# Transformer block with differential attention, Fourier mixing and product-key experts

A Trainium2 kernel in raw Bass, and a series of changes to it. Each change is traced through the code, then its result is given.

The kernel runs one transformer block over five row blocks of 128, with each engine following its own instruction stream and semaphores ordering them. Phase 1 streams weight chunks through a three-slot ring, fills eight PSUM banks in a fixed job order and builds the attention and Fourier inputs. Phase 2 merges, normalises and transposes into `h2T`. It then runs product-key retrieval in the block order `ORDER`, while Pool, ACT, DVE and PE build dense gates for the four sample blocks in quads of four rows, and SP stores them through `gbuf` to `gates_d`. Finally `h2T` is split into `hT_hi` and `hT_lo`, and SP, ACT, DVE and PE loop over expert groups, with the prompt block served by gathered rows.

## The inputs

The reference program's inputs, by name, type and shape:

~~~text
x_prompt: float32 [1, 128, 1024]
x_sample: float32 [1, 512, 1024]
cache_k: float32 [1, 1, 128, 4, 128]
cache_v: float32 [1, 1, 128, 4, 128]
c: float32 [1, 1024]
c_ctx: float32 [1024]
w_mod: float32 [1, 1024, 6144]
b_mod: float32 [1, 6144]
norm1_g: float32 [1, 1024]
w_in: float32 [1, 1024, 2048]
lam_q1: float32 [1, 64]
lam_k1: float32 [1, 64]
lam_q2: float32 [1, 64]
lam_k2: float32 [1, 64]
subln_g: float32 [1, 128]
w_fourier: float32 [1, 4, 128, 128]
w_out: float32 [1, 1024, 1024]
norm2_g: float32 [1, 1024]
w_query: float32 [1, 1024, 2048]
sub_keys: float32 [1, 8, 2, 128, 128]
expert_u: float32 [1, 16384, 1024]
expert_v: float32 [1, 16384, 1024]
final_g: float32 [1024]
~~~

## The kernel

This version passes the check below. Parts that the changes do not touch are left out, as marked.

~~~python
import math
from contextlib import ExitStack
import numpy as np
import concourse.bass as bass
from concourse import mybir
ds = bass.ds
P = 128
D = 1024
KD = D // P
NBLK = 5
NSMP = 4
H = 4
DH = 64
NC = 512
MOD_CH = 12
IN_CH = 4
OUT_CH = 2
KEYS_S = 640
PH = 8
TOPK = 16
NKEY = 128
SLOTS = PH * TOPK
LAM_INIT = 0.8 - 0.6 * math.exp(-0.3 * 0)
EPS = 1e-6
NEG = -3.0e38
WRING = 3
NB1 = NKEY
GRP = 4
NGRP = NB1 // GRP
TS = NSMP * P
ROWS = 8
RR = 4
ORDER = (1, 2, 3, 4, 0)
QUAD = 4
QUADS = P // QUAD
PARTS = 8
PART = QUADS // PARTS
# ... lines 38 to 63 left out
    def query(b, g):
        return [(("query", b, g), "act"), (("score", b, g), "dve")]
# ... lines 66 to 74 left out
    def __init__(self, jobs, nbanks):
        self.pos = {name: n for n, (name, _) in enumerate(jobs)}
        self.who = [w for _, w in jobs]
        self.nbanks = nbanks
        self.total = len(jobs)
    def emptied(self, n):
        return self.who[n], sum(w == self.who[n] for w in self.who[:n + 1])
    def count(self, who):
        return sum(w == who for w in self.who)
def program(nc, xall, condT, w_mod, b_mod, norm1_g, w_in, lam4, subln_g, w_fourier, w_out, norm2_g,
# ... lines 85 to 87 left out
    ALU, ACT, AX = mybir.AluOpType, mybir.ActivationFunctionType, mybir.AxisListType
    B1, B2 = Banks(_phase1_jobs(), 8), Banks(_phase2_jobs(), 4)
    ctx = ExitStack()
    with ctx:
        def sb(name, shape, dt=f32):
            return ctx.enter_context(nc.sbuf_tensor(name, shape, dt))
        def sem(name):
            return ctx.enter_context(nc.semaphore(name))
# ... lines 96 to 115 left out
        ARENA = 51200
        arena = sb("arena", [P, WO])
        with nc.sbuf_tensor("arena_w", [P, ARENA - WO], f32) as arena_w:
            pass
        def cutout(lo, n, rows=slice(0, P)):
            return arena[rows, lo:lo + n] if lo < WO else arena_w[rows, lo - WO:lo - WO + n]
        X = cutout(XO, 5120).rearrange("p (b d) -> p b d", b=NBLK)
        F = cutout(XO, 2560).rearrange("p (b n) -> p b n", b=NBLK)
# ... lines 124 to 128 left out
        HT = cutout(BO, 5120).rearrange("p (k t) -> p k t", k=KD)
# ... lines 130 to 134 left out
        M = cutout(MO, 6144).rearrange("p (c w d) -> p c w d", c=2, w=3)
# ... lines 136 to 160 left out
        XF = cutout(MO, 5120).rearrange("p (b d) -> p b d", b=NBLK)
# ... lines 162 to 179 left out
        V = creg[:, 5632:8704].rearrange("p (b n) -> p b n", b=6)
# ... lines 181 to 187 left out
        wf = creg[:, 14848:15360].rearrange("p (g n) -> p g n", g=4)
        x1_d = nc.dram_tensor("x1_scratch", (NBLK * P, D), f32, kind="Internal").ap()
        gates_d = nc.dram_tensor("gates_scratch", (NB1, P, TS), f32, kind="Internal").ap()
        ps = ctx.enter_context(nc.psum_tensor("ps", [P, 8, NC], f32))
        s_x = sem("s_x"); s_cond = sem("s_cond"); s_const = sem("s_const"); s_bmod = sem("s_bmod")
        s_gbc = sem("s_gbc"); s_kc = sem("s_kc"); s_vc = sem("s_vc"); s_rope = sem("s_rope")
        s_dft = sem("s_dft"); s_wf = sem("s_wf"); s_wq = sem("s_wq"); s_keys = sem("s_keys"); s_fing = sem("s_fing")
        s_chunk = [sem(f"s_chunk{i}") for i in range(WRING)]
        s_chunk_used = sem("s_chunk_used")
        s_xr = [sem(f"s_xr{b}") for b in range(NBLK)]
        s_out = sem("s_out")
        s_set = sem("s_set"); s_exps = sem("s_exps"); s_sil = sem("s_sil")
        s_lamsum = sem("s_lamsum"); s_lamexp = sem("s_lamexp"); s_lam = sem("s_lam")
        s_fill1 = sem("s_fill1"); s_act1 = sem("s_act1"); s_dve1 = sem("s_dve1")
        s_rows = sem("s_rows"); s_bc = sem("s_bc")
        s_sq1 = sem("s_sq1"); s_var1 = sem("s_var1"); s_rstd1 = sem("s_rstd1"); s_h1 = sem("s_h1"); s_mod2 = sem("s_mod2")
        s_head = sem("s_head")
        s_scores = sem("s_scores"); s_amax = sem("s_amax"); s_exp = sem("s_exp"); s_w = sem("s_w")
        s_wT = sem("s_wT"); s_wTc = sem("s_wTc"); s_pv = sem("s_pv"); s_asq = sem("s_asq"); s_avar = sem("s_avar")
        s_arstd = sem("s_arstd"); s_att = sem("s_att"); s_attT = sem("s_attT"); s_mix = sem("s_mix")
        s_fill2 = sem("s_fill2"); s_act2 = sem("s_act2"); s_dve2 = sem("s_dve2")
        s_x1 = sem("s_x1"); s_sq2 = sem("s_sq2"); s_var2 = sem("s_var2"); s_rstd2 = sem("s_rstd2"); s_h2 = sem("s_h2")
        s_top = sem("s_top"); s_gexp = sem("s_gexp"); s_idx = sem("s_idx"); s_gate = sem("s_gate")
        s_staged = sem("s_staged"); s_ix = sem("s_ix")
        s_spill = sem("s_spill"); s_xf = sem("s_xf"); s_wq7 = sem("s_wq7")
        s_sel = sem("s_sel"); s_selT = sem("s_selT"); s_diff = sem("s_diff"); s_dsq = sem("s_dsq"); s_lhs1 = sem("s_lhs1"); s_rhs1 = sem("s_rhs1")
        s_gq = sem("s_gq"); s_gev = sem("s_gev"); s_gout = sem("s_gout")
        s_hThi = sem("s_hThi"); s_hTlo = sem("s_hTlo"); s_acc0 = sem("s_acc0")
        s_uin = [sem(f"s_uin{i}") for i in range(2)]
        s_vin = [sem(f"s_vin{i}") for i in range(2)]
        s_gin = [sem(f"s_gin{i}") for i in range(4)]
        s_uhi = sem("s_uhi"); s_ulo = sem("s_ulo"); s_vhi = sem("s_vhi"); s_vlo = sem("s_vlo")
        s_a = sem("s_a"); s_ge = sem("s_ge"); s_c = sem("s_c"); s_chi = sem("s_chi"); s_clo = sem("s_clo")
        s_vb = sem("s_vb"); s_flush = sem("s_flush")
        s_row = [sem(f"s_row{i}") for i in range(RR)]
        s_used = sem("s_used"); s_gelu = sem("s_gelu"); s_coef = sem("s_coef")
        s_x2 = sem("s_x2"); s_sq3 = sem("s_sq3"); s_var3 = sem("s_var3"); s_rstd3 = sem("s_rstd3"); s_y = sem("s_y")
        s_step = sem("s_step"); s_accfree = sem("s_accfree"); s_setp = sem("s_setp")
        DFT_C = MOD_CH + IN_CH
        OUT_C = DFT_C + 1
        CHUNKS = OUT_C + OUT_CH
        IN_ORDER = {"k": 0, "q": 1, "v": 2, "f": 3}
        IN_COL = {"q": 0, "k": 1, "v": 2, "f": 3}
        w_mod_v = w_mod.rearrange("(k p) n -> p k n", p=P)
        w_in_v = w_in.rearrange("(k p) n -> p k n", p=P)
        w_out_v = w_out.rearrange("(k p) n -> p k n", p=P)
        dftS = chunk[:, DFT_C % WRING].rearrange("p (m s) n -> p m s n", m=2)
        w_query_v = w_query.rearrange("(k p) n -> p k n", p=P)
        UNITS = [(b, h) for b in range(NBLK) for h in range(H)]
        def seq(u):
            return 1 if u[0] else 0
        block = ctx.enter_context(nc.Block())
        @block.sync
        def _(sp):
            sp.dma_start(X, xall.rearrange("(b p) d -> p b d", p=P)).then_inc(s_x, 16)
            for i in range(CHUNKS):
                if i >= WRING:
                    sp.wait_ge(s_chunk_used, i - WRING + 1)
                if i < MOD_CH:
                    src = w_mod_v[:, :, i * NC:(i + 1) * NC]
                elif i < DFT_C:
                    c = [IN_COL[x] for x in ("k", "q", "v", "f")][i - MOD_CH]
                    src = w_in_v[:, :, c * NC:(c + 1) * NC]
                elif i == DFT_C:
                    src = dft_seq_d
                else:
                    c = i - OUT_C
                    src = w_out_v[:, :, c * NC:(c + 1) * NC]
                sp.dma_start(chunk[:, i % WRING], src).then_inc(s_chunk[i % WRING], 16)
                if i == WRING:
                    sp.wait_ge(s_h1, NBLK)
                    sp.dma_start(dftC, dft_ch_d).then_inc(s_dft, 16)
                    sp.dma_start(wf, w_fourier).then_inc(s_dft, 16)
            sp.wait_ge(s_wT, len(UNITS))
            for b in range(NBLK):
                sp.dma_start(X[:, b], xall[b * P:(b + 1) * P, :]).then_inc(s_xr[b], 16)
            sp.wait_ge(s_mix, NBLK)
            sp.wait_ge(s_out, 32)
            sp.dma_start(wq, w_query_v[:, 0:7, :]).then_inc(s_wq, 16)
            sp.wait_ge(s_x1, 2 * NBLK)
            sp.dma_start(x1_d.rearrange("(b p) d -> p b d", p=P), X).then_inc(s_spill, 16)
            sp.wait_ge(s_fill2, B2.pos[("h2T", NBLK - 1, 1)] + 1)
            sp.dma_start(wq7, w_query_v[:, 7, :]).then_inc(s_wq7, 16)
            sp.dma_start(keys, keysT).then_inc(s_keys, 16)
            def load_u(n, r):
                sp.dma_start(U_in[:, r], expert_uT[ds(n, 1)].rearrange("a p k n -> (a p) k n") if not isinstance(n, int)
                             else expert_uT[n]).then_inc(s_uin[r], 16)
            def load_v(n, r):
                sp.dma_start(V_in[:, r], expert_v[ds(n * P, P), :] if not isinstance(n, int)
                             else expert_v[n * P:(n + 1) * P, :]).then_inc(s_vin[r], 16)
            def load_gates(n, j):
                sp.dma_start(gate_in[:, j], gates_d[ds(n, 1)].rearrange("a p t -> (a p) t") if not isinstance(n, int)
                             else gates_d[n]).then_inc(s_gin[j], 16)
            for b in range(1, NBLK):
                if b == NBLK - 1:
                    sp.wait_ge(s_fill2, B2.total)
                    for j in range(2):
                        load_u(j, j)
                sp.wait_ge(s_gev, QUADS * b)
                sp.dma_start(gates_d[:, :, (b - 1) * P:b * P].rearrange("i p t -> p i t"), gbuf).then_inc(s_gout, 16)
            sp.wait_ge(s_gout, 16 * NSMP)
            for j in range(2):
                load_v(j, j)
                load_gates(j, j)
            for j in range(2, GRP):
                sp.wait_ge(s_ulo, j - 1)
                load_u(j, j % 2)
                sp.wait_ge(s_vlo, j - 1)
                load_v(j, j % 2)
                load_gates(j, j)
            with sp.Fori(1, NGRP) as i:
                for j in range(GRP):
                    n = i * GRP + j
                    sp.wait_ge(s_ulo, n - 1)
                    load_u(n, j % 2)
                    sp.wait_ge(s_vlo, n - 1)
                    load_v(n, j % 2)
                    sp.wait_ge(s_c, n - 3)
                    load_gates(n, j)
            sp.dma_start(fing, final_g.unsqueeze(0).broadcast_to([P, D])).then_inc(s_fing, 16)
            sp.wait_ge(s_hTlo, 1)
            sp.dma_start(XF, x1_d.rearrange("(b p) d -> p b d", p=P)).then_inc(s_xf, 16)
            for b in range(NBLK):
# ... lines 311 to 314 left out
        def _(pool):
# ... lines 316 to 319 left out
            def spread_mod(j):
                pool.wait_ge(s_rows, j + 1)
                part, half = j // 2, j % 2
                cols = slice(half * NC, (half + 1) * NC)
                for c in range(2):
                    if part < 2:
                        dst = M1[:, c, 1 - part, cols]
                    else:
                        dst = G2[:, c, cols] if part == 5 else M[:, c, {2: G1, 3: SH2, 4: SC2}[part], cols]
                    pool.partition_broadcast(dst, rows[32 * c:32 * c + 1, j % 2, :], P).then_inc(s_bc, 1)
            for j in range(4):
                spread_mod(j)
# ... lines 332 to 338 left out
            for b in range(NBLK):
                pool.wait_ge(s_avar, b + 1)
                pool.tensor_tensor(ss4[:, 1, :], ss4[:, 0, :], powe[:, 0:H], ALU.pow).then_inc(s_arstd, 1)
            for b in range(NBLK):
                pool.wait_ge(s_var2, b + 1)
                pool.tensor_tensor(rstd[:, b:b + 1], ss[:, b:b + 1], powe[:, 0:1], ALU.pow).then_inc(s_rstd2, 1)
            for b in range(1, NBLK):
                pool.wait_ge(s_selT, b)
                for p in range(QUADS):
# ... lines 348 to 350 left out
                    pool.tensor_tensor(lhs1[q % LR], iota[:, :].unsqueeze(1).broadcast_to([P, QUAD, NKEY]),
                                       selT[:, b % 2, 1, p * QUAD:(p + 1) * QUAD].unsqueeze(2).broadcast_to([P, QUAD, NKEY]),
                                       ALU.subtract).then_inc(s_diff, 1)
            def fetch(table, i, t, first, base):
                st = i * (ROWS // 2) + t
# ... lines 356 to 368 left out
            pool.wait_ge(s_idx, 1)
            pool.wait_ge(s_fill2, B2.total)
            for t in range(ROWS // 2):
                fetch(expert_u, 0, t, t < 2, 0)
# ... lines 373 to 382 left out
        def _(act):
            act.dma_start(cond[:, :, :], condT).then_inc(s_cond, 16)
            act.dma_start(bmod, b_mod).then_inc(s_bmod, 16)
            act.dma_start(ident[:, :], ident_d).then_inc(s_const, 16)
            act.dma_start(lamv[:, :, :], lam4.unsqueeze(0).broadcast_to([P, 4, DH])).then_inc(s_const, 16)
            act.dma_start(gsub[:, :], subln_g.unsqueeze(1)).then_inc(s_const, 16)
            act.dma_start(gbc[:, 0, :], norm1_g.unsqueeze(0).broadcast_to([P, D])).then_inc(s_gbc, 16)
# ... lines 390 to 392 left out
            def emptied1():
                return s_act1
            act.wait_ge(s_cond, 16)
            act.wait_ge(s_set, 1)
            act.activation(sil[:, :, 0:2], cond[:, :, :], ACT.Exp, scale=-1.0).then_inc(s_exps, 1)
            act.wait_ge(s_lamsum, 1)
            act.activation(lam[:, 2:4], lam[:, 0:2], ACT.Exp).then_inc(s_lamexp, 1)
            act.wait_ge(s_x, 16)
            for b in range(NBLK):
                if b:
                    act.wait_ge(s_sq1, b)
                act.activation(junk, X[:, b], ACT.Square, accum_out=ss[:, b:b + 1]).then_inc(s_sq1, 1)
            def bank1(*name):
                i = B1.pos[name]
                act.wait_ge(s_fill1, i + 1)
                return ps[:, i % 8, :]
            for j in range(MOD_CH):
                src = bank1("mod", j)
                if j >= 2:
                    act.wait_ge(s_bc, 2 * (j - 1))
                act.copy(rows[0:33, j % 2, :], src[0:33, :]).then_inc(s_rows, 1)
                act.wait_ge(s_rows, j + 1)
                act.nop().then_inc(s_act1, 1)
            def heads_out(name, dst):
                act.copy(dst, bank1(*name).rearrange("p (h t) -> p h t", h=H)).then_inc(s_act1, 1)
            act.wait_ge(s_mod2, 1)
            act.wait_ge(s_h1, NBLK)
            act.dma_start(ropec[:, 0], cos_d).then_inc(s_rope, 16)
            act.dma_start(ropec[:, 1], sin_d).then_inc(s_rope, 16)
            act.dma_start(V[:, 1, :], cache_v).then_inc(s_vc, 16)
            heads_out(("keyT", "cache"), kT[:, :, P:2 * P])
            for b in range(NBLK):
                for half in range(2):
                    src = bank1("hT", b, half).rearrange("p (k t) -> p k t", k=4)
                    act.copy(HT[:, 4 * half:4 * half + 4, b * P:(b + 1) * P], src).then_inc(s_act1, 1)
            for ci, c in enumerate(("k", "q")):
                for b in range(NBLK):
                    if b == 0:
                        if ci:
                            act.wait_ge(s_fill1, B1.pos[("headT", "k", NBLK - 1)] + 1)
                            act.wait_ge(s_out, 16)
                        act.copy(heads[:, 0, :], bank1("z", c, 0)).then_inc(s_act1, 1)
                        if ci == 0:
                            act.wait_ge(s_act1, B1.emptied(B1.pos[("z", "k", 0)])[1])
                            act.dma_start(state_k, heads[:, 0, :]).then_inc(s_out, 16)
                    else:
# ... lines 439 to 443 left out
            for b in range(NBLK):
                vb = 0 if b == 0 else b + 1
                act.copy(V[:, vb, :], bank1("z", "v", b)).then_inc(s_act1, 1)
                if b == 0:
                    act.wait_ge(s_act1, B1.emptied(B1.pos[("z", "v", 0)])[1])
                    act.dma_start(state_v, V[:, 0, :]).then_inc(s_out, 16)
            for b in range(NBLK):
                act.copy(F[:, b, :], bank1("z", "f", b)).then_inc(s_act1, 1)
            act.copy(fold[:, 0], bank1("fold", 0).rearrange("p (g n) -> p g n", g=4)).then_inc(s_act1, 1)
            units = [(s, g) for s in range(2) for g in range(4)]
            def mix_out(u):
                s, g = u
                src = bank1("fmix", s, g)
                if s == 0:
                    act.copy(mixT[:, 4 + g, 0:P], src[:, 0:P]).then_inc(s_act1, 1)
                else:
                    act.copy(mixT[:, 4 + g, P:NBLK * P], src).then_inc(s_act1, 1)
            for i, u in enumerate(units):
                w = NC if u[0] else P
                src = bank1("fcos", *u)
                act.copy(fstage[:, i % 2, 0, 0:w], src[:, 0:w]).then_inc(s_act1, 1)
                if i:
                    mix_out(units[i - 1])
            mix_out(units[-1])
            def keys_of(b):
                return P if b == 0 else KEYS_S // 2
            def exps(i):
                b, h = UNITS[i]
                for m in range(2):
                    act.wait_ge(s_scores, 2 * i + m + 1)
                    act.wait_ge(s_amax, i + 1)
                    if i >= 1:
                        act.wait_ge(s_w, i)
                    n_ = keys_of(b)
                    src = ps[:, 2 * m:2 * m + (1 if b == 0 else 2), 0:n_]
                    dst = probs[:, m, 0:(1 if b == 0 else 2) * n_].rearrange("p (z n) -> p z n", n=n_)
                    act.activation(dst, src, ACT.Exp, bias=amax[:, i % 2, m:m + 1], scale=DH ** -0.5,
                                   accum_out=asum[:, i % 2, m:m + 1]).then_inc(s_exp, 1)
            def weights_out(i):
                b, h = UNITS[i]
                act.wait_ge(s_wT, i + 1)
                if i >= 2:
                    act.wait_ge(s_pv, i - 1)
                if b == 0:
                    act.copy(WtT[:, i % 2, 0, :], ps[:, 4, 0:P]).then_inc(s_wTc, 1)
                else:
                    act.copy(WtT[:, i % 2, 0:4, :], ps[:, 4, :].rearrange("p (s n) -> p s n", s=4))
                    act.copy(WtT[:, i % 2, 4, :], ps[:, 5, 0:P]).then_inc(s_wTc, 1)
            def att_squares(b):
                act.wait_ge(s_pv, H * (b + 1))
                if b:
                    act.wait_ge(s_attT, b)
                for h in range(H):
                    ins = act.activation(att[:, h * P:(h + 1) * P], ps[:, 6, h * P:(h + 1) * P], ACT.Square,
                                         accum_out=ss4[:, 0, h:h + 1])
                ins.then_inc(s_asq, 1)
            def att_out(b):
                act.wait_ge(s_attT, b + 1)
                act.activation(mixT[:, 0:4, b * P:(b + 1) * P], ps[:, 7, :].rearrange("p (h t) -> p h t", h=H),
                               ACT.Copy, scale=lam[:, 7:8]).then_inc(s_mix, 1)
            act.wait_ge(s_lam, 1)
            for i in range(len(UNITS) + 1):
# ... lines 506 to 517 left out
            def bank2(*name):
                i = B2.pos[name]
                act.wait_ge(s_fill2, i + 1)
                return ps[:, i % 4, :]
            act.wait_ge(s_h2, NBLK)
            for b in range(NBLK):
                for half in range(2):
                    src = bank2("h2T", b, half).rearrange("p (k t) -> p k t", k=4)
                    act.copy(h2T[:, 4 * half:4 * half + 4, b * P:(b + 1) * P], src).then_inc(s_act2, 1)
            def one_hot(q):
                act.wait_ge(s_diff, q + 1)
                act.activation(lhs1[q % LR], lhs1[q % LR], ACT.Square).then_inc(s_dsq, 1)
                act.wait_ge(s_dsq, q + 1)
                act.activation(lhs1[q % LR], lhs1[q % LR], ACT.Relu, bias=1.0, scale=-1.0).then_inc(s_lhs1, 1)
            def dense_gates(b, part):
                for p in range(part * PART, (part + 1) * PART):
                    q = (b - 1) * QUADS + p
                    act.wait_ge(s_gq, q + 1)
                    act.copy(gbuf[:, :, p * QUAD:(p + 1) * QUAD],
                             ps[:, 4 + q % 4, :].rearrange("p (t n) -> p n t", t=QUAD)).then_inc(s_gev, 1)
                    if p + LR - 1 < QUADS:
                        one_hot(q + LR - 1)
            def query_out(b, g):
                act.copy(qTq, bank2("query", b, g).rearrange("p (g t) -> p g t", g=4)).then_inc(s_act2, 1)
            def sel_out(b):
                act.copy(selT[:, b % 2], bank2("selT", b)[:, 0:3 * P].rearrange("p (w t) -> p w t", w=3)).then_inc(s_act2, 1)
                act.wait_ge(s_act2, B2.emptied(B2.pos[("selT", b)])[1])
                act.nop().then_inc(s_selT, 1)
                for p in range(LR - 1):
                    one_hot((b - 1) * QUADS + p)
            act.wait_ge(s_spill, 16)
            query_out(ORDER[0], 0)
            query_out(ORDER[0], 1)
            for n, b in enumerate(ORDER):
                if n:
                    sel_out(n)
                if n >= 2:
                    act.wait_ge(s_gout, 16 * (n - 1))
                ahead = [(b, 2), (b, 3)] + ([(ORDER[n + 1], 0), (ORDER[n + 1], 1)] if n + 1 < NBLK else [])
                for part in range(PARTS):
                    if part % 2 and part // 2 < len(ahead):
                        query_out(*ahead[part // 2])
                    if part == PARTS - 3 and n + 1 == NBLK:
                        act.wait_ge(s_fill2, B2.total)
                        act.copy(hT_hi[:, :, :], h2T[:, :, P:]).then_inc(s_hThi, 1)
                    if part == PARTS - 2:
                        act.wait_ge(s_top, n + 1)
                        act.activation(top[:, :, :], top[:, :, :], ACT.Exp).then_inc(s_gexp, 1)
                    if n:
                        dense_gates(n, part)
            def split_u(n, r, k, first):
                act.wait_ge(s_uin[r], k)
                if not first:
                    act.wait_ge(s_a, n - 1)
                act.copy(U_hi[:, r], U_in[:, r]).then_inc(s_uhi, 1)
            def experts(i, first, last):
                for j in range(GRP):
                    n = i * GRP + j
                    if not (last and j == GRP - 1):
                        split_u(n + 1, (j + 1) % 2, 16 * (i * 2 + (j + 1) // 2 + 1), first and j == 0)
                    act.wait_ge(s_vin[j % 2], 16 * (i * 2 + j // 2 + 1))
                    if not first:
                        act.wait_ge(s_vb, 8 * i)
                    act.copy(V_hi[:, j], V_in[:, j % 2]).then_inc(s_vhi, 1)
                    act.wait_ge(s_a, n + 1)
                    if not (first and j < 2):
                        act.wait_ge(s_clo, n - 1)
                    act.activation(act_t[:, j % 2], ps[:, j % 2, :], ACT.Gelu).then_inc(s_ge, 1)
                    act.wait_ge(s_c, n + 1)
                    act.copy(C_hi[:, j], act_t[:, j % 2]).then_inc(s_chi, 1)
            split_u(0, 0, 16, True)
            experts(0, True, False)
# ... lines 590 to 600 left out
        def _(dve):
            steps = [0]
            def link(ins):
                steps[0] += 1
                ins.then_inc(s_step, 1)
                dve.wait_ge(s_step, steps[0])
# ... lines 607 to 639 left out
            dve.nop().then_inc(s_mod2, 1)
            def bank1(*name):
                i = B1.pos[name]
                dve.wait_ge(s_fill1, i + 1)
                return ps[:, i % 8, :]
# ... lines 645 to 670 left out
            for c in ("k", "q"):
                for b in range(1, NBLK):
# ... lines 673 to 675 left out
                    count += 1
            dve.tensor_copy(fold[:, 1], bank1("fold", 1).rearrange("p (g n) -> p g n", g=4)).then_inc(s_dve1, 1)
            units = [(s, g) for s in range(2) for g in range(4)]
            for i, u in enumerate(units):
# ... lines 680 to 685 left out
            def neg_max(i):
                b, h = UNITS[i]
                dve.wait_ge(s_scores, 2 * i + 2)
                if i >= 2:
                    dve.wait_ge(s_exp, 2 * (i - 1))
                z, n_ = (1, P) if b == 0 else (2, KEYS_S // 2)
                src = ps[:, 0:4, :].rearrange("p (m z) n -> p m z n", m=2)[:, :, 0:z, 0:n_]
                link(dve.tensor_reduce(amax[:, i % 2, :], src, AX.XY, ALU.max, negate=True))
                dve.tensor_scalar(amax[:, i % 2, :], amax[:, i % 2, :], DH ** -0.5, None, ALU.mult).then_inc(s_amax, 1)
            def combine(i):
                b, h = UNITS[i]
                n_ = P if b == 0 else KEYS_S
                dve.wait_ge(s_exp, 2 * i + 2)
                link(dve.reciprocal(asum[:, i % 2, :], asum[:, i % 2, :]))
                dve.tensor_tensor(asum[:, i % 2, 1:2], asum[:, i % 2, 1:2], lam[:, 5:6], ALU.mult)
                if i >= 2:
                    dve.wait_ge(s_wT, i - 1)
                link(dve.tensor_scalar(Wt[:, i % 2, 0:n_], probs[:, 0, 0:n_], asum[:, i % 2, 0:1], None, ALU.mult))
                dve.scalar_tensor_tensor(out=Wt[:, i % 2, 0:n_], in0=probs[:, 1, 0:n_], scalar=asum[:, i % 2, 1:2],
                                         in1=Wt[:, i % 2, 0:n_], op0=ALU.mult, op1=ALU.add).then_inc(s_w, 1)
            def att_norm(b):
                dve.wait_ge(s_asq, b + 1)
                dve.tensor_scalar(ss4[:, 0, :], ss4[:, 0, :], 1.0 / P, EPS, ALU.mult, ALU.add).then_inc(s_avar, 1)
                dve.wait_ge(s_arstd, b + 1)
                dve.tensor_tensor(att.rearrange("p (h e) -> p h e", h=H), ps[:, 6, :].rearrange("p (h e) -> p h e", h=H),
                                  ss4[:, 1, :].unsqueeze(2).broadcast_to([P, H, P]), ALU.mult).then_inc(s_att, 1)
# ... lines 712 to 719 left out
            def bank2(*name):
                i = B2.pos[name]
                dve.wait_ge(s_fill2, i + 1)
                return ps[:, i % 4, :]
            for b in range(NBLK):
                c = min(b, 1)
                dve.wait_ge(s_xr[b], 16)
                for half in range(2):
                    cols = slice(half * NC, (half + 1) * NC)
                    src = bank2("merge", b, half)
                    dve.tensor_tensor(H2[:, b, cols], src, M[:, c, G1, cols], ALU.mult).then_inc(s_dve2, 1)
                    dve.wait_ge(s_dve2, B2.emptied(B2.pos[("merge", b, half)])[1])
                    dve.tensor_tensor(X[:, b, cols], X[:, b, cols], H2[:, b, cols], ALU.add).then_inc(s_x1, 1)
            for b in range(NBLK):
# ... lines 734 to 740 left out
            def note(ins):
                steps[0] += 1
                ins.then_inc(s_step, 1)
                return steps[0]
# ... lines 745 to 786 left out
            def select(n):
                b = ORDER[n]
                link(dve.tensor_copy(gsum[:, 1, :], top[:, :, 0]))
                dve.tensor_tensor(top[:, :, :], top[:, :, :],
                                  gsum[:, 1, :].unsqueeze(2).broadcast_to([P, PH, TOPK]),
                                  ALU.subtract).then_inc(s_top, 1)
                link(dve.tensor_copy(idxf.rearrange("p h w j -> p (h w j)"), besti[:, :, :, :].rearrange("p h w j -> p (h w j)")))
                link(dve.tensor_scalar(posb[:, :, :], pos[:, :, :], 4, None, ALU.logical_shift_right))
                link(dve.tensor_scalar(pos[:, :, :], pos[:, :, :], 15, None, ALU.bitwise_and))
                if n:
                    dve.wait_ge(s_fill2, B2.pos[("selT", n)] + 1)
                for w, source in ((0, posb), (1, pos)):
                    link(dve.tensor_copy(posf[:, :], source[:, :, :].rearrange("p h j -> p (h j)")))
# ... lines 800 to 807 left out
            def gate_weights(n):
                b = ORDER[n]
                dve.wait_ge(s_gexp, n + 1)
                link(dve.tensor_reduce(gsum[:, 0, :], top[:, :, :], AX.X, ALU.add))
                link(dve.reciprocal(gsum[:, 0, :], gsum[:, 0, :]))
                dve.tensor_tensor(gates[:, min(b, 1), :].rearrange("p (h j) -> p h j", h=PH), top[:, :, :],
                                  gsum[:, 0, :].unsqueeze(2).broadcast_to([P, PH, TOPK]), ALU.mult).then_inc(s_gate, 1)
            def gate_rows(b, part):
                if part == 0:
                    dve.wait_ge(s_selT, b)
                for p in range(part * PART, (part + 1) * PART):
                    q = (b - 1) * QUADS + p
                    if q >= RR1:
                        dve.wait_ge(s_gq, q - RR1 + 1)
                    for t in range(QUAD):
                        at = p * QUAD + t
                        ins = dve.tensor_scalar(rhs1[q % RR1][:, t, :], iota[:, :], selT[:, b % 2, 0, at:at + 1],
                                                selT[:, b % 2, 2, at:at + 1], ALU.is_equal, ALU.mult)
                    ins.then_inc(s_rhs1, 1)
            dve.wait_ge(s_out, 32)
            dve.wait_ge(s_spill, 16)
            for n, b in enumerate(ORDER):
                for g in range(4):
                    key_tops(b, g)
                    if n and g:
                        gate_rows(n, 2 * g - 2)
                    dve.wait_ge(s_step, steps[0])
                    pair_tops(g)
                    if n and g:
                        gate_rows(n, 2 * g - 1)
                dve.wait_ge(s_step, steps[0])
                select(n)
                if n:
                    gate_rows(n, PARTS - 2)
                    gate_rows(n, PARTS - 1)
                if n + 1 == NBLK:
                    dve.wait_ge(s_hThi, 1)
                    dve.tensor_tensor(hT_lo[:, :, :], h2T[:, :, P:], hT_hi[:, :, :].bitcast(f32),
                                      ALU.subtract).then_inc(s_hTlo, 1)
                gate_weights(n)
            def split_u(n, r, first):
                dve.wait_ge(s_uhi, n + 1)
                dve.tensor_tensor(U_lo[:, r], U_in[:, r], U_hi[:, r].bitcast(f32), ALU.subtract).then_inc(s_ulo, 1)
            def experts(i, first, last, prompt_row):
                for j in range(GRP):
                    n = i * GRP + j
                    if not (last and j == GRP - 1):
                        split_u(n + 1, (j + 1) % 2, False)
                    dve.wait_ge(s_vhi, n + 1)
                    dve.tensor_tensor(V_lo[:, j], V_in[:, j % 2], V_hi[:, j].bitcast(f32), ALU.subtract).then_inc(s_vlo, 1)
                    dve.wait_ge(s_gin[j], 16 * (i + 1))
                    dve.wait_ge(s_ge, n + 1)
                    dve.tensor_tensor(act_t[:, j % 2], act_t[:, j % 2], gate_in[:, j], ALU.mult).then_inc(s_c, 1)
                    dve.wait_ge(s_chi, n + 1)
                    dve.tensor_tensor(C_lo[:, j], act_t[:, j % 2], C_hi[:, j].bitcast(f32), ALU.subtract).then_inc(s_clo, 1)
                for q in range(8):
                    prompt_row(i, q)
                    dve.wait_ge(s_vb, 8 * i + q + 1)
                    part = acc[:, q // 2, (q % 2) * NC:(q % 2 + 1) * NC]
                    dve.tensor_tensor(part, part, ps[:, 4 + q % 4, :], ALU.add).then_inc(s_flush, 1)
            def dot_row(i, q):
                r = q % RR
                dve.wait_ge(s_row[r], 16 * (2 * i + q // RR + 1))
                at = i * ROWS + q
                dst = dots[:, at:at + 1] if isinstance(at, int) else dots[:, ds(at, 1)]
                dve.scalar_tensor_tensor(out=rowr[:, r, :], in0=rowr[:, r, :], scalar=1.0, in1=H2[:, 0],
                                         op0=ALU.mult, op1=ALU.mult, accum_out=dst).then_inc(s_used, 1)
            def add_row(i, q):
                r = q % RR
                dve.wait_ge(s_row[r], 16 * (2 * i + q // RR + 1))
                dve.wait_ge(s_used, i * ROWS + q)
                at = (i - NGRP // 2) * ROWS + q
                c = coef[:, at:at + 1] if isinstance(at, int) else coef[:, ds(at, 1)]
                dve.scalar_tensor_tensor(out=acc0, in0=rowr[:, r, :], scalar=c, in1=acc0,
                                         op0=ALU.mult, op1=ALU.add).then_inc(s_used, 1)
            split_u(0, 0, True)
            dve.wait_ge(s_gate, NBLK)
            dve.wait_ge(s_gq, QUADS * NSMP)
            dve.memset(cutout(XO, 5120), 0.0).then_inc(s_acc0, 1)
            dve.wait_ge(s_acc0, 1)
# ... lines 888 to 911 left out
        def _(pe):
            def bank1(*name):
                i = B1.pos[name]
                if i >= 8:
                    who, n = B1.emptied(i - 8)
                    pe.wait_ge(s_act1 if who == "act" else s_dve1, n)
                return ps[:, i % 8, :]
            def chunk_ready(i):
                pe.wait_ge(s_chunk[i % WRING], 16 * (i // WRING + 1))
            pe.wait_ge(s_sil, 1)
            pe.wait_ge(s_set, 1)
# ... lines 923 to 945 left out
            def z(c, b):
                i = MOD_CH + IN_ORDER[c]
                out = bank1("z", c, b)
                if b == 0:
                    chunk_ready(i)
                pe.wait_ge(s_act1, B1.emptied(B1.pos[("hT", b, 1)])[1])
                for k in range(KD):
                    last = nc.tensor.matmul(out, HT[:, k, b * P:(b + 1) * P], chunk[:, i % WRING, k, :],
# ... lines 954 to 958 left out
            def headT(c, b):
                out = bank1("headT", c, b)
                who, n = B1.emptied(B1.pos[("z", c, b)])
                pe.wait_ge(s_act1 if who == "act" else s_dve1, n)
                for h in range(H):
                    last = nc.tensor.transpose(out[:, h * P:(h + 1) * P], heads[:, b % 2, h * P:(h + 1) * P], ident[:, :])
                last.then_inc(s_fill1, 1)
# ... lines 966 to 976 left out
            for m in range(2):
                nc.tensor.matmul(bank1("fold", m), dftC[:, 2 * m, :], wf, start=True, stop=True).then_inc(s_fill1, 1)
            units = [(s, g) for s in range(2) for g in range(4)]
            def fourier_pos(u):
                s, g = u
                for m, name in enumerate(("fcos", "fsin")):
                    out = bank1(name, s, g)
                    fcols = slice(g * P, (g + 1) * P)
                    if s == 0:
                        last = nc.tensor.matmul(out[:, 0:P], F[:, 0, fcols], dftC[:, m, :], start=True, stop=True)
                    else:
                        for b in range(NSMP):
                            last = nc.tensor.matmul(out, F[:, 1 + b, fcols], dftS[:, m, b, :], start=(b == 0), stop=(b == NSMP - 1))
                    last.then_inc(s_fill1, 1)
            def fourier_ch(u):
                s, g = u
                i = units.index(u)
                w = NC if s else P
                out = bank1("fmix", s, g)
                pe.wait_ge(s_act1, B1.emptied(B1.pos[("fcos", s, g)])[1])
                pe.wait_ge(s_dve1, B1.emptied(B1.pos[("fsin", s, g)])[1])
                nc.tensor.matmul(out[:, 0:w], fold[:, 0, g, :], fstage[:, i % 2, 0, 0:w], start=True, stop=False)
                nc.tensor.matmul(out[:, 0:w], fold[:, 1, g, :], fstage[:, i % 2, 1, 0:w], start=False, stop=True).then_inc(s_fill1, 1)
# ... lines 1000 to 1044 left out
            def attT(b):
                pe.wait_ge(s_att, b + 1)
                if b:
                    pe.wait_ge(s_mix, b)
                for h in range(H):
                    last = nc.tensor.transpose(ps[:, 7, h * P:(h + 1) * P], att[:, h * P:(h + 1) * P], ident[:, :])
                last.then_inc(s_attT, 1)
# ... lines 1052 to 1059 left out
            def bank2(*name):
                i = B2.pos[name]
                if i >= 4:
                    who, n = B2.emptied(i - 4)
                    pe.wait_ge(s_act2 if who == "act" else s_dve2, n)
                return ps[:, i % 4, :]
# ... lines 1066 to 1101 left out
            def selT_fill(b):
                pe.wait_ge(s_gate, b)
                out = bank2("selT", b)
                for w, src in enumerate((sel[:, 0, :], sel[:, 1, :], gates[:, 1, :])):
                    last = nc.tensor.transpose(out[:, w * P:(w + 1) * P], src, ident[:, :])
                last.then_inc(s_fill2, 1)
            def dense_gates(b, part):
                for p in range(part * PART, (part + 1) * PART):
                    q = (b - 1) * QUADS + p
                    pe.wait_ge(s_lhs1, q + 1)
                    pe.wait_ge(s_rhs1, q + 1)
                    if q >= 4:
                        pe.wait_ge(s_gev, q - 3)
                    for t in range(QUAD):
                        last = nc.tensor.matmul(ps[:, 4 + q % 4, t * P:(t + 1) * P], lhs1[q % LR][:, t, :],
                                                rhs1[q % RR1][:, t, :], start=True, stop=True)
                    last.then_inc(s_gq, 1)
# ... lines 1119 to 1136 left out
            def products3(out, hi, lo, rhi, rlo, start, stop):
                nc.tensor.matmul(out, hi, rhi, start=start, stop=False)
                nc.tensor.matmul(out, hi, rlo, start=False, stop=False)
                return nc.tensor.matmul(out, lo, rhi, start=False, stop=stop)
# ... lines 1141 to 1180 left out
    def dft(n):
        a = 2 * np.pi * ((np.arange(n)[:, None] * np.arange(n)[None, :]) % n) / n
        return np.cos(a) / np.sqrt(n), np.sin(a) / np.sqrt(n)
# ... lines 1184 to 1188 left out
def kernel(**inputs):
# ... lines 1190 to 1209 left out
    args = [nc.dram_tensor(f"in_{k}", v.shape, f32, kind="ExternalInput").ap() for k, v in arrays.items()]
    outs = {"y": (NBLK * P, D), "state_k": (P, NC), "state_v": (P, NC)}
    args += [nc.dram_tensor(f"out_{k}", s, f32, kind="ExternalOutput").ap() for k, s in outs.items()]
# ... lines 1213 to 1218 left out
~~~

## The check

Each version is built for the chip and then run in the instruction-level simulator with its race detector on. The run must end, and the outputs must be finite and agree with the reference within bounds. A version can fail by a data race (a PSUM bank conflict among them), a semaphore race, a deadlock, NaN or inf, wrong values, a read of memory that it has not written, or a refusal by the build. The simulator fills memory that was never written with NaN and refuses most reads of bytes that still belong to an earlier tile.

## Change 1, to the kernel above

~~~diff
--- before.py
+++ after.py
@@ -557,14 +557,14 @@
                 for part in range(PARTS):
                     if part % 2 and part // 2 < len(ahead):
                         query_out(*ahead[part // 2])
-                    if part == PARTS - 3 and n + 1 == NBLK:
-                        act.wait_ge(s_fill2, B2.total)
-                        act.copy(hT_hi[:, :, :], h2T[:, :, P:]).then_inc(s_hThi, 1)
                     if part == PARTS - 2:
                         act.wait_ge(s_top, n + 1)
                         act.activation(top[:, :, :], top[:, :, :], ACT.Exp).then_inc(s_gexp, 1)
                     if n:
                         dense_gates(n, part)
+                if n + 1 == NBLK:
+                    act.wait_ge(s_fill2, B2.total)
+                    act.copy(hT_hi[:, :, :], h2T[:, :, P:]).then_inc(s_hThi, 1)
             def split_u(n, r, k, first):
                 act.wait_ge(s_uin[r], k)
                 if not first:
~~~

The change moves ACT's copy of `h2T` into `hT_hi`, with its `s_fill2` wait and `s_hThi` increment, from part `PARTS - 3` of the last block to after the part loop. Two things are to be checked: whether ACT's remaining `dense_gates` parts can finish while DVE waits on `s_hThi`, and whether `h2T` and the bytes of `hT_hi` are free of other use at the later point.

In the last block `n` is 4 and the quads are 96 to 127. ACT waits on `s_gq` at `q + 1` for each, and PE's quad needs `s_lhs1`, `s_rhs1` and an older `s_gev`. DVE issues `gate_rows` parts 0 to 5 in its `g` loop, then `select(n)`, then parts 6 and 7, and only then `dve.wait_ge(s_hThi, 1)`. All 128 `s_rhs1` increments and the fifth `s_top` therefore precede that wait. ACT's last query copies stand at parts 1 and 3, and the last `selT_fill` asks `s_gate` for 4, which `gate_weights(3)` gives. Nothing in the printed lines that ACT needs lies behind `s_hThi`.

ACT writes `h2T` before the block loop, and the printed lines after that only read it. DVE's subtraction reads `h2T` and `hT_hi` after the last `gate_rows`, so both already had to outlive ACT's writes of `gbuf`, `lhs1` and `top` in parts 5 to 7. SP's first `load_v` and `load_gates` calls, for `j` 0 and 1, were never ordered behind that read, so their bytes are separate as well. The `XF` load waits on `s_hTlo`. One copy and one increment still precede the one subtraction.

Verdict: it passes the check.

Result: the version passed the check.

## Change 2, to the kernel above

~~~diff
--- before.py
+++ after.py
@@ -203,7 +203,7 @@
         s_sq1 = sem("s_sq1"); s_var1 = sem("s_var1"); s_rstd1 = sem("s_rstd1"); s_h1 = sem("s_h1"); s_mod2 = sem("s_mod2")
         s_head = sem("s_head")
         s_scores = sem("s_scores"); s_amax = sem("s_amax"); s_exp = sem("s_exp"); s_w = sem("s_w")
-        s_wT = sem("s_wT"); s_wTc = sem("s_wTc"); s_pv = sem("s_pv"); s_asq = sem("s_asq"); s_avar = sem("s_avar")
+        s_wT = sem("s_wT"); s_wTc = sem("s_wTc"); s_pv = sem("s_pv"); s_praw = sem("s_praw"); s_asq = sem("s_asq"); s_avar = sem("s_avar")
         s_arstd = sem("s_arstd"); s_att = sem("s_att"); s_attT = sem("s_attT"); s_mix = sem("s_mix")
         s_fill2 = sem("s_fill2"); s_act2 = sem("s_act2"); s_dve2 = sem("s_dve2")
         s_x1 = sem("s_x1"); s_sq2 = sem("s_sq2"); s_var2 = sem("s_var2"); s_rstd2 = sem("s_rstd2"); s_h2 = sem("s_h2")
@@ -239,8 +239,9 @@
         block = ctx.enter_context(nc.Block())
         @block.sync
         def _(sp):
-            sp.dma_start(X, xall.rearrange("(b p) d -> p b d", p=P)).then_inc(s_x, 16)
             for i in range(CHUNKS):
+                if i == 1:
+                    sp.dma_start(X, xall.rearrange("(b p) d -> p b d", p=P)).then_inc(s_x, 16)
                 if i >= WRING:
                     sp.wait_ge(s_chunk_used, i - WRING + 1)
                 if i < MOD_CH:
@@ -254,7 +255,7 @@
                     c = i - OUT_C
                     src = w_out_v[:, :, c * NC:(c + 1) * NC]
                 sp.dma_start(chunk[:, i % WRING], src).then_inc(s_chunk[i % WRING], 16)
-                if i == WRING:
+                if i == DFT_C - 1:
                     sp.wait_ge(s_h1, NBLK)
                     sp.dma_start(dftC, dft_ch_d).then_inc(s_dft, 16)
                     sp.dma_start(wf, w_fourier).then_inc(s_dft, 16)
~~~

The change declares a semaphore `s_praw`, issues the `X` load after the first `chunk` load, and moves the `dftC` and `wf` loads from `i == WRING` to `i == DFT_C - 1`. Two things are to be checked: whether every reader of `X` is still held by `s_x`, and whether the `s_h1` wait and `s_dft` loads at their new place complete without needing a later `chunk` load.

The first printed reads of `X` are ACT's squares, behind `act.wait_ge(s_x, 16)`. The moved load is the only DMA that increments `s_x`, by 16. It is issued at `i == 1`, and the first `s_chunk_used` wait stands at `i == 3`, so no wait precedes it. DVE's later update of `X` waits on `s_xr[b]`, which this diff leaves alone. Every printed reader stays held. Nothing waits on `s_praw` or increments it.

`DFT_C - 1` is 15. Before chunk 15 may overwrite chunk 12's slot, SP has waited for `s_chunk_used` at 13. Chunk 12 serves `z("k", b)`, whose matmuls wait on `s_act1` for the `hT` copies, and ACT makes those behind `act.wait_ge(s_h1, NBLK)`. So `s_h1` is already 5 when SP asks for it, and no chunk after 15 is involved. The printed reads of `dftC` and `wf` are the fold and Fourier matmuls, which follow `z` and `headT`. The earlier load had to survive until those matmuls, so no other writer touches these bytes between the two places.

Verdict: it passes the check.

Result: the version passed the check.

## Change 3, on top of change 1

~~~diff
--- before.py
+++ after.py
@@ -269,6 +269,9 @@
             sp.wait_ge(s_fill2, B2.pos[("h2T", NBLK - 1, 1)] + 1)
             sp.dma_start(wq7, w_query_v[:, 7, :]).then_inc(s_wq7, 16)
             sp.dma_start(keys, keysT).then_inc(s_keys, 16)
+            for b in range(1, NBLK):
+                sp.wait_ge(s_gev, QUADS * b)
+                sp.dma_start(gates_d[:, :, (b - 1) * P:b * P].rearrange("i p t -> p i t"), gbuf).then_inc(s_gout, 16)
             def load_u(n, r):
                 sp.dma_start(U_in[:, r], expert_uT[ds(n, 1)].rearrange("a p k n -> (a p) k n") if not isinstance(n, int)
                              else expert_uT[n]).then_inc(s_uin[r], 16)
@@ -278,13 +281,9 @@
             def load_gates(n, j):
                 sp.dma_start(gate_in[:, j], gates_d[ds(n, 1)].rearrange("a p t -> (a p) t") if not isinstance(n, int)
                              else gates_d[n]).then_inc(s_gin[j], 16)
-            for b in range(1, NBLK):
-                if b == NBLK - 1:
-                    sp.wait_ge(s_fill2, B2.total)
-                    for j in range(2):
-                        load_u(j, j)
-                sp.wait_ge(s_gev, QUADS * b)
-                sp.dma_start(gates_d[:, :, (b - 1) * P:b * P].rearrange("i p t -> p i t"), gbuf).then_inc(s_gout, 16)
+            sp.wait_ge(s_fill2, B2.total)
+            for j in range(2):
+                load_u(j, j)
             sp.wait_ge(s_gout, 16 * NSMP)
             for j in range(2):
                 load_v(j, j)
~~~

The change has SP issue all the `gbuf` stores to `gates_d` first, and only then wait for `B2.total` and load the first two `U_in` slots. Two things are to be checked: whether all `s_gev` counts can be reached before any `s_uin` increment, and whether each `gbuf` store still reads its own block before ACT, held by `s_gout`, refills the buffer.

`s_gev` rises once per quad in ACT's `dense_gates`, 32 per block and 128 in all. Each quad waits on `s_gq`, which PE raises after `s_lhs1`, `s_rhs1` and an older `s_gev`. ACT's first `s_uin` wait is in `split_u(0, 0, 16, True)`, after the whole block loop, and DVE's `split_u` waits on `s_uhi`, which that same call raises. No quad depends on `U_in`, so SP passes 32, 64, 96 and 128. It then waits for `B2.total`, whose fills depend on no `U_in` load either, and loads slots 0 and 1 with the same increments of 16.

Before filling `gbuf` for block 2, 3 or 4, ACT waits on `s_gout` at 16, 32 or 48. Store `b` waits for `s_gev` at `32 * b`, and that count cannot grow until store `b` has landed and added its 16. Each store thus reads its own block. `sp.wait_ge(s_gout, 16 * NSMP)` asks for 64, exactly four stores, before any `load_gates`. The `U_in` loads only come later than they did, still behind `B2.total`.

Verdict: it passes the check.

Result: the version passed the check.

## Change 4, on top of change 3

~~~diff
--- before.py
+++ after.py
@@ -839,11 +839,9 @@
                 if n:
                     gate_rows(n, PARTS - 2)
                     gate_rows(n, PARTS - 1)
-                if n + 1 == NBLK:
-                    dve.wait_ge(s_hThi, 1)
-                    dve.tensor_tensor(hT_lo[:, :, :], h2T[:, :, P:], hT_hi[:, :, :].bitcast(f32),
-                                      ALU.subtract).then_inc(s_hTlo, 1)
                 gate_weights(n)
+            dve.wait_ge(s_hThi, 1)
+            dve.tensor_tensor(hT_lo[:, :, :], h2T[:, :, P:], hT_hi[:, :, :].bitcast(f32), ALU.subtract).then_inc(s_hTlo, 1)
             def split_u(n, r, first):
                 dve.wait_ge(s_uhi, n + 1)
                 dve.tensor_tensor(U_lo[:, r], U_in[:, r], U_hi[:, r].bitcast(f32), ALU.subtract).then_inc(s_ulo, 1)
~~~

The change moves DVE's `s_hThi` wait and `hT_lo` subtraction from before the last `gate_weights` call to after the block loop. Two things are to be checked: whether `h2T`, `hT_hi` and the bytes of `hT_lo` stay free of conflicting access once `s_gate` reaches `NBLK`, and whether every consumer of `hT_lo` is still held by `s_hTlo` without blocking the last `gate_weights`.

The fifth `s_gate` increment now precedes the subtraction. Printed waits on `s_gate` are `selT_fill(b)`, for the banks that `sel_out` empties with `n` from 1 to 4, and DVE's own `dve.wait_ge(s_gate, NBLK)`, which stands behind the subtraction in DVE's stream. The Trainium skill's page "TensorE: Matmul & The Clock Gate" states that VectorE's queue is strict FIFO. The memset after that wait covers `X`. SP's spill reads `X` with nothing holding back ACT's `h2T` copies, since ACT waits on `s_spill` only after them, so `X` and `h2T` are apart. The memset already followed the writes of `hT_hi` and `hT_lo`, which the expert products still need, so it does not touch them.

`s_hTlo` is still raised once, by the subtraction itself, so any wait at 1, SP's before loading `XF` among them, still means that `hT_lo` is written. `gate_weights(4)` waits for `s_gexp` at 5. ACT gives it at part 6 after `s_top` at 5, which `select(4)` has given. ACT then finishes parts 6 and 7 on the 128 `s_rhs1` counts, copies `hT_hi` and raises `s_hThi`; DVE proceeds.

Verdict: it passes the check.

Result: the version passed the check.

## Change 5, on top of change 1

~~~diff
--- before.py
+++ after.py
@@ -269,6 +269,9 @@
             sp.wait_ge(s_fill2, B2.pos[("h2T", NBLK - 1, 1)] + 1)
             sp.dma_start(wq7, w_query_v[:, 7, :]).then_inc(s_wq7, 16)
             sp.dma_start(keys, keysT).then_inc(s_keys, 16)
+            for b in range(1, NBLK):
+                sp.wait_ge(s_gev, QUADS * b)
+                sp.dma_start(gates_d[:, :, (b - 1) * P:b * P].rearrange("i p t -> p i t"), gbuf).then_inc(s_gout, 16)
             def load_u(n, r):
                 sp.dma_start(U_in[:, r], expert_uT[ds(n, 1)].rearrange("a p k n -> (a p) k n") if not isinstance(n, int)
                              else expert_uT[n]).then_inc(s_uin[r], 16)
@@ -840,11 +843,9 @@
                 if n:
                     gate_rows(n, PARTS - 2)
                     gate_rows(n, PARTS - 1)
-                if n + 1 == NBLK:
-                    dve.wait_ge(s_hThi, 1)
-                    dve.tensor_tensor(hT_lo[:, :, :], h2T[:, :, P:], hT_hi[:, :, :].bitcast(f32),
-                                      ALU.subtract).then_inc(s_hTlo, 1)
                 gate_weights(n)
+            dve.wait_ge(s_hThi, 1)
+            dve.tensor_tensor(hT_lo[:, :, :], h2T[:, :, P:], hT_hi[:, :, :].bitcast(f32), ALU.subtract).then_inc(s_hTlo, 1)
             def split_u(n, r, first):
                 dve.wait_ge(s_uhi, n + 1)
                 dve.tensor_tensor(U_lo[:, r], U_in[:, r], U_hi[:, r].bitcast(f32), ALU.subtract).then_inc(s_ulo, 1)
~~~

The change adds a loop of `gbuf` stores to `gates_d` ahead of SP's existing one, which stays, and moves DVE's `hT_lo` subtraction after its block loop. Two things are to be checked: whether every store to a block's columns of `gates_d` happens while `gbuf` holds that block, and whether `s_gout` at `16 * NSMP` means that all stores have landed before `load_gates` reads.

The added loop stores blocks 1 to 4, at `s_gev` 32, 64, 96 and 128, and leaves `gbuf` holding block 4. The old loop then finds every `s_gev` wait already met. Its stores for `b` 1 to 3 put block 4's gates into the columns of blocks 1 to 3, which is wrong data. They are ordered after the first stores there: reaching `s_gev` 128 required ACT to pass `act.wait_ge(s_gout, 16 * (n - 1))` at 48.

For `b == 4` the same `gates_d` columns, 384 to 511, are written twice. The first of these stores brings `s_gout` to 64, and SP has learned only of 48 through ACT; the waits on `s_fill2` and `s_gev` say nothing about that store. The Trainium skill's "DMA: Bandwidth & Descriptors" states that two DMAs on one queue are not ordered in their writes. This is a data race, met while the stores are issued, before any output is compared. With eight stores adding 128, `s_gout` at `16 * NSMP` also no longer means that all have landed.

Verdict: it fails with a data race.

Result: the version failed with a data race.

~~~text
RaceCondition: Single-core race (core 0)
WRITE(gates_scratch) without proper synchronization with prior op WRITE(gates_scratch) that updates s_gout to 64, but this WRITE only waited on s_gout >= 48. Both are SDMA packets (numbered per (queue, engine) ring, over the whole run, in the order their producers registered them): prior is packets on HWDGE queue of SP (qSPDynamicHW) engines 0,1,2,3,4,5,6,7,8,9,10,11,12,13,14,15 (#34 on engine 0); current is packets on HWDGE queue of SP (qSPDynamicHW) engines 0,1,2,3,4,5,6,7,8,9,10,11,12,13,14,15 (#40 on engine 0): same ring (engine 0), but no packet from #34 up to (not including) #40 carries  [cut]
[cut]
~~~

## Change 6, to the kernel above

~~~diff
--- before.py
+++ after.py
@@ -254,7 +254,7 @@
                     c = i - OUT_C
                     src = w_out_v[:, :, c * NC:(c + 1) * NC]
                 sp.dma_start(chunk[:, i % WRING], src).then_inc(s_chunk[i % WRING], 16)
-                if i == WRING:
+                if i == DFT_C - 1:
                     sp.wait_ge(s_h1, NBLK)
                     sp.dma_start(dftC, dft_ch_d).then_inc(s_dft, 16)
                     sp.dma_start(wf, w_fourier).then_inc(s_dft, 16)
@@ -414,7 +414,8 @@
                 act.wait_ge(s_rows, j + 1)
                 act.nop().then_inc(s_act1, 1)
             def heads_out(name, dst):
-                act.copy(dst, bank1(*name).rearrange("p (h t) -> p h t", h=H)).then_inc(s_act1, 1)
+                act.activation(dst, bank1(*name).rearrange("p (h t) -> p h t", h=H), ACT.Copy,
+                               scale=DH ** -0.5 if name[1] == "q" else 1.0).then_inc(s_act1, 1)
             act.wait_ge(s_mod2, 1)
             act.wait_ge(s_h1, NBLK)
             act.dma_start(ropec[:, 0], cos_d).then_inc(s_rope, 16)
~~~

The change moves the `dftC` and `wf` loads to `i == DFT_C - 1` and makes `heads_out` an activation copy that scales query heads by `DH ** -0.5`. Two things are to be checked: whether the `s_dft` loads still arrive ahead of PE's first use without blocking the `chunk` ring, and whether the scores receive `DH ** -0.5` exactly once across `heads_out`, `neg_max` and `exps`.

Chunk 15 is issued after `s_chunk_used` at 13, so chunk 12's `z("k", b)` matmuls have run. They wait on ACT's `hT` copies, which stand behind `act.wait_ge(s_h1, NBLK)`, so SP's `s_h1` wait at the new place is already met. The `dftC` and `wf` loads follow with no further chunk needed, and PE's printed reads of them are the fold and Fourier matmuls after `z`. The ring is not blocked.

The Trainium skill's "ScalarE: Activation LUTs" gives an activation as `func(scale * in + bias)`. `heads_out` now multiplies the query heads by `DH ** -0.5`, which is 1/8 for `DH` 64, so every raw score arrives divided by 8. `neg_max` still multiplies the negated maximum by `DH ** -0.5`, and `exps` still passes `scale=DH ** -0.5`. The exponent becomes (s − max)/64 where (s − max)/8 is meant. The subtraction of the maximum stays consistent, so nothing overflows, but both softmax maps are far too flat. The mixed values, and everything computed from the attention output, are wrong.

Verdict: it gives wrong values.

Result: the version gave wrong values.

~~~text
output 0 (1, 128, 1024): relative error 3.154e-01 (under 2e-2 is asked for); farthest at (0, 6, 981): -2.206559658050537 for 0.46917060017585754
output 1 (1, 512, 1024): relative error 2.591e-01 (under 2e-2 is asked for); farthest at (0, 352, 78): 0.6751102209091187 for -2.1115615367889404
output 2 (1, 1, 128, 4, 128): relative error 9.199e-07 (under 2e-2 is asked for); farthest at (0, 0, 66, 3, 75): -4.83754825592041 for -4.837540626525879
output 3 (1, 1, 128, 4, 128): relative error 9.182e-07 (under 2e-2 is asked for); farthest at (0, 0, 92, 2, 53): 4.487929344177246 for 4.4879374504089355
~~~
